# A change to a kernel

A Trainium2 kernel in Tile for eight cores. Each change is traced through the code before it is run; then its result is given, and at the end why.

## The inputs

From the reference program:

~~~python
D_MODEL = 1024
BATCH = 1
SEQ = 1024
DEPTH = 1
N_NSA_HEADS = 8
N_KV_HEADS = 2
GQA_GROUP = N_NSA_HEADS // N_KV_HEADS
HEAD_DIM = 64
NSA_WIDTH = N_NSA_HEADS * HEAD_DIM
KV_WIDTH = N_KV_HEADS * HEAD_DIM
N_BRANCHES = 3
N_GATES = N_BRANCHES * N_NSA_HEADS
CMP_BLOCK = 32
CMP_STRIDE = 16
CMP_HIDDEN = 4 * HEAD_DIM
SLC_BLOCK = 64
SLC_TOPK = 16
N_LOCAL_BLOCKS = 2
WINDOW = 512
Q_BLOCK = 128
GMLP_WIDTH = D_MODEL - NSA_WIDTH
N_GMLP_GROUPS = 8
GMLP_GROUP_DIM = GMLP_WIDTH // N_GMLP_GROUPS
GMLP_CHUNK = 128
IN_WIDTH = NSA_WIDTH + 6 * KV_WIDTH + N_GATES + 2 * GMLP_WIDTH
D_FF = ((8 * D_MODEL + 3 * 256 - 1) // (3 * 256)) * 256
N_BUCKETS = 32
REL_MAX_DISTANCE = 128
RMS_EPS = 1e-6
LN_EPS = 1e-5
kernel_name = "nsa_gmlp_parallel_hybrid"
gather_blocks = jax.vmap(jax.vmap(lambda blocks, ix: blocks[ix]))
_drawn_inputs = setup_float32
def setup_float32(seed: int = 0) -> dict:
    key = jax.random.key(0)
    ks = jax.random.split(key, 20)
    f32 = jnp.float32
    L = DEPTH
    def nrm(k, shape, scale):
        return jax.random.normal(k, shape, f32) * scale
    def gain(k, shape):
        return 1.0 + 0.05 * jax.random.normal(k, shape, f32)
    return {
        "x": nrm(ks[0], (BATCH, SEQ, D_MODEL), 1.0),
        "rel_bias": nrm(ks[1], (N_BUCKETS, N_NSA_HEADS), 0.5),
        "norm_mix_pre": gain(ks[2], (L, D_MODEL)),
        "norm_mix_post": gain(ks[3], (L, D_MODEL)),
        "norm_ffn_pre": gain(ks[4], (L, D_MODEL)),
        "norm_ffn_post": gain(ks[5], (L, D_MODEL)),
        "w_in": nrm(ks[6], (L, D_MODEL, IN_WIDTH), D_MODEL ** -0.5),
        "cmp_pos_k": nrm(ks[7], (L, CMP_BLOCK, HEAD_DIM), 0.1),
        "cmp_w1_k": nrm(ks[8], (L, CMP_BLOCK * HEAD_DIM, CMP_HIDDEN), (CMP_BLOCK * HEAD_DIM) ** -0.5),
        "cmp_w2_k": nrm(ks[9], (L, CMP_HIDDEN, HEAD_DIM), CMP_HIDDEN ** -0.5),
        "cmp_pos_v": nrm(ks[10], (L, CMP_BLOCK, HEAD_DIM), 0.1),
        "cmp_w1_v": nrm(ks[11], (L, CMP_BLOCK * HEAD_DIM, CMP_HIDDEN), (CMP_BLOCK * HEAD_DIM) ** -0.5),
        "cmp_w2_v": nrm(ks[12], (L, CMP_HIDDEN, HEAD_DIM), CMP_HIDDEN ** -0.5),
        "gmlp_ln_g": gain(ks[13], (L, GMLP_WIDTH)),
        "gmlp_ln_b": nrm(ks[14], (L, GMLP_WIDTH), 0.02),
        "gmlp_w_s": nrm(ks[15], (L, N_GMLP_GROUPS, GMLP_CHUNK, GMLP_CHUNK), GMLP_CHUNK ** -0.5),
        "gmlp_b_s": gain(ks[16], (L, N_GMLP_GROUPS, GMLP_CHUNK)),
        "w_out": nrm(ks[17], (L, D_MODEL, D_MODEL), D_MODEL ** -0.5),
        "w_gate_up": nrm(ks[18], (L, D_MODEL, 2 * D_FF), D_MODEL ** -0.5),
        "w_down": nrm(ks[19], (L, D_FF, D_MODEL), D_FF ** -0.5),
    }
def setup_float32(seed=0):
    import zlib
    import numpy as np
    out = dict(_drawn_inputs(seed))
    spreads = {}
    factors = {'cmp_pos_k': 8.0, 'gmlp_ln_b': 6.888}
    for name, (base, spread) in spreads.items():
        noise = np.random.default_rng([zlib.crc32(name.encode()), seed]).standard_normal(out[name].shape)
        drawn = base * np.exp(spread * noise) if base else spread * noise
        out[name] = jnp.asarray(drawn.astype(out[name].dtype))
    for name, factor in factors.items():
        out[name] = (out[name] * factor).astype(out[name].dtype)
    return out
def setup_inputs():
    return {k: jnp.asarray(v).astype(jnp.bfloat16) for k, v in setup_float32(0).items()}
~~~

## The kernel

This version passes the check below. Lines that stand in the diff are not repeated here, as marked.

~~~python
import math
import numpy as np
import ml_dtypes
import concourse.bass as bass
from concourse import mybir
from concourse.replica_groups import PhysicalAddress, get_dma_mask_from_physical, logical_to_physical_core_id
ACT = mybir.ActivationFunctionType
OP = mybir.AluOpType
AX = mybir.AxisListType
BF = mybir.dt.bfloat16
F32 = mybir.dt.float32
PSUM = bass.MemoryType.PSUM
DRAM = bass.MemoryType.DRAM
ALL = [list(range(8))]
NEG = -1e30
def input_shard_spec():
    return {
        "x": (None, ("core_a", "core_b", "hbm"), None),
        "rel_bias": (None, ("core_a", "core_b", "hbm")),
    }
def _bucket(d):
    n = np.maximum(d, 0)
    nf = np.maximum(n, 16).astype(np.float32)
    large = 16 + (np.log(nf / np.float32(16)) / np.float32(math.log(8.0)) * np.float32(16)).astype(np.int32)
    return np.where(n < 16, n, np.minimum(large, 31))
def _consts():
    eye = np.eye(128, dtype=np.float32)
    anti63 = np.zeros((128, 64), np.float32)
    for p in range(63):
        anti63[p, 62 - p] = 1
    oh = np.zeros((128, 128), np.float32)
    b = _bucket(np.arange(128))
    for n in range(128):
        oh[b[n], n] += 1
        oh[31, n] -= 1
    oh[32] = 1
    ohr = oh[:, ::-1]
    misc = np.concatenate([eye, eye[:, ::-1], anti63, oh, ohr], 1).astype(ml_dtypes.bfloat16)
# ... lines 39 to 45 stand in the diff
    V, S, G, T, SY = nc.vector, nc.scalar, nc.gpsimd, nc.tensor, nc.sync
    x_d = ins["x"][0]
    w_in = ins["w_in"][0]
    c_misc, c_e8 = _consts()
    misc_d = nc.inline_tensor(c_misc, "c_misc")
    e8_d = nc.inline_tensor(c_e8, "c_e8")
    with tc.sbuf_pool(name="sb", bufs=1) as P, tc.psum_pool(name="ps", bufs=2) as Q, \
            tc.tile_pool(name="dr", bufs=1, space=DRAM) as D, tc.manual_schedule():
        def sb(name, shape, dt=BF, **kw):
            return P.tile(shape, dt, name=name, **kw)
        def psA(dt=F32):
            return Q.tile([128, 1024], F32, name="psA", tag="A", bufs=2)
        def psB(shape=(128, 512), dt=F32, tag="B"):
            return Q.tile(list(shape), dt, name="ps" + tag, tag=tag, bufs=2 if tag == "B" else 1)
        def mm(o, l, r, start=True, stop=True):
            return T.matmul(o, l, r, start=start, stop=stop)
        def load(dst, src, after=None, eng=SY):
            d = eng.dma_start(dst, src)
            if after is not None:
                tc.add_manual_dep(d.ins, after.ins.name,
                                  mybir.DependencyInfo(mybir.DependencyClass.Sync, mybir.DependencyReason.DATA),
                                  reason="bulk load behind an exchange")
            return d
# ... lines 69 to 87 stand in the diff
        warm = sb("warm", [128, 128])
        V.memset(warm[:], 0.0)
        mhalf = sb("mhalf", [128, 1], F32)
        G.memset(mhalf[:], -0.5)
        tl = sb("tl", [33, 20])
        G.memset(tl[:], 0.0)
        G.memset(tl[32:33, 0:8], NEG)
        G.memset(tl[32:33, 19:20], NEG)
        edge = sb("edge", [128, 128])
        G.memset(edge[:], 0.0)
        G.affine_select(out=edge[:], in_=edge[:], pattern=[[-1, 128]], compare_op=OP.is_gt, fill=NEG, base=0,
                        channel_multiplier=1)
        def spin(n, ps):
            for _ in range(n):
                mm(ps[:, 0:512].rearrange("p (a b) -> p a b", a=4), warm[:], warm[:].unsqueeze(1).to_broadcast([128, 4, 128]))
        wps = psB(tag="F")
        spin(7, wps)
        junk = sb("junk", [128, 1024], tag="junk")
        ss = sb("ss", [128, 2], F32)
        S.activation(junk[:, 0:512], xt[:, 0:512], ACT.Square, scale=1 / 32, accum_out=ss[:, 0:1])
        V.scalar_tensor_tensor(junk[:, 512:1024], xt[:, 512:1024], 1 / 1024, xt[:, 512:1024], OP.mult, OP.mult,
                               accum_out=ss[:, 1:2])
        rs = sb("rs", [128, 1], F32)
        def rstd(dst, s2, eps=1e-6):
            V.scalar_tensor_tensor(dst, s2[:, 0:1], eps, s2[:, 1:2], OP.add, OP.add)
            G.tensor_tensor(dst, dst, mhalf[:], OP.pow)
        rstd(rs[:], ss)
        pg = psB((128, 16), BF)
        T.transpose(pg[:], gp[:], ident[0:16, 0:16])
        g8 = sb("g8", [128, 16], F32)
        V.tensor_copy(g8[:], pg[:])
        xs = sb("xs", [128, 1024], tag="xs")
        V.tensor_scalar(xs[:], xt[:], rs[:], None, OP.mult)
        spin(3, wps)
        v2 = sb("v2", [128, 8, 134], tag="v2")
        G.memset(v2[:, :, 64:65], 1.0)
        G.memset(v2[:, :, 129:134], 1.0)
# ... lines 125 to 137 stand in the diff
        transp(xT, xs, g8[:, 0:8])
        V.tensor_copy(tl[0:32, 8:9], tab[:])
        V.tensor_copy(tl[0:32, 18:19], tab[:])
        pw = psB(tag="B")
        mm(pw[0:16, 0:128], tl[:, 0:16], oh)
        mm(pw[32:36, 0:128], tl[:, 16:20], ohr)
        wfs = sb("wfs", [36, 128])
        V.tensor_copy(wfs[0:16], pw[0:16, 0:128])
        V.tensor_copy(wfs[32:36], pw[32:36, 0:128])
        wf = D.tile([16, 128], BF, name="wf")
        wr = D.tile([4, 128], BF, name="wr")
        SY.dma_start(wr[:], wfs[32:36])
        SY.dma_start(wf[:], wfs[0:16])
        hk = sb("hk", [128, 2, 128])
        SY.dma_start(hk[:, 0, :], bass.AP(wr.tensor, 256, [[1, 128], [1, 128]]))
        SY.dma_start(hk[:, 1, :], bass.AP(wr.tensor, 128, [[1, 128], [1, 128]]))
        cb = sb("cb", [63, 1024])
        SY.dma_start(cb[:], bass.AP(wf.tensor, 1, [[16, 63], [1, 1024]]))
        posr = sb("posr", [32, 128])
        load(posr[:, 0:64], ins["cmp_pos_k"][0], eng=S)
# ... lines 158 to 165 stand in the diff
        recQ = sb("recQ", [128, 2, 8, 128])
        recK = sb("recK", [128, 8, 128])
        c2 = sb("c2", [128, 2, 1040])
        rv = sb("rv", [128, 8, 134])
        lo, hi = slice(0, 64), slice(64, 128)
        V.memset(recQ[hi, 0], 0.0)
        V.memset(recQ[lo, 1], 0.0)
        spin(2, wps)
        pk = psB((128, 2, 128), tag="V")
        for t, c in enumerate((768, 1024)):
            for k in range(8):
                mm(pk[:, t, :], wA[:, k, c:c + 128], xT[:, k, :], k == 0, k == 7)
        ck = sb("ck", [128, 2, 128])
        V.tensor_copy(ck[:], pk[:])
        for t, dst in enumerate((lo, hi)):
            for g, src in enumerate((lo, hi)):
                V.tensor_copy(tk[dst, g * 4:g * 4 + 4, :], ck[src, t, :].unsqueeze(1).to_broadcast([64, 4, 128]))
        tq4 = tq[:].rearrange("p (t e) f -> p t e f", e=2)
        for t in range(2):
            pq = psA()[:, 0:256].rearrange("p (h f) -> p h f", h=2)
            for h in range(2):
                for k in range(8):
                    c = (t * 2 + h) * 128
                    mm(pq[:, h, :], wA[:, k, c:c + 128], xT[:, k, :], k == 0, k == 7)
            for e, src in enumerate((lo, hi)):
                for dst in (lo, hi):
                    o = tq4[dst, t * 2:t * 2 + 2, e, :]
                    if t:
                        S.mul(o, pq[src], 0.125)
                    else:
                        V.tensor_scalar(o, pq[src], 0.125, None, OP.mult)
        with tc.collective(replica_groups=ALL, shared_outs=[recQ[:], recK[:], c2[:], rv[:]], sems=3) as cc:
            n0 = cc.remote_dma_broadcast_einops(recK[:], tk[:], remote_sem=cc.sems[0], rearrange="R p S f -> S p R f")
            for br, rows in enumerate((lo, hi)):
                n0 += cc.remote_dma_broadcast_einops(recQ[rows, br], tq[rows], remote_sem=cc.sems[0],
                                                     rearrange="R p S f -> S p R f")
            pc = psB((128, 2, 128))
            for t, c in enumerate((512, 640)):
                for k in range(8):
                    mm(pc[:, t, :], wA[:, k, c:c + 128], xT[:, k, :], k == 0, k == 7)
            cv = sb("cv", [128, 2, 128])
# ... lines 207 to 213 stand in the diff
            for k in range(8):
                mm(pv[:, 0, 128:256], xT[:, k, :], wA[:, k, 1152:1280], k == 0, k == 7)
            for k in range(8):
                mm(pv[:, 1, 0:24], xT[:, k, :], wA[:, k, 1280:1304], k == 0, k == 7)
            gt = sb("gt", [128, 24], F32)
            S.activation(gt[:], pv[:, 1, 0:24], ACT.Tanh, scale=0.5)
            for b in range(2):
                dst = v2[:, :, b * 65:b * 65 + 64].rearrange("p (g r) d -> p g r d", g=2)
                src = pv[:, 0, b * 128:(b + 1) * 128].rearrange("p (g d) -> p g d", g=2)
                for g in range(2):
                    S.copy(dst[:, g], src[:, g, :].unsqueeze(1).to_broadcast([128, 4, 64]))
            V.tensor_scalar(v2[:, :, 130:133], gt[:].rearrange("p (h b) -> p h b", b=3), 0.5, 0.5, OP.mult, OP.add)
            n1 = 0
            for half, off in ((lo, 16), (hi, 0)):
                for kv in range(2):
                    n1 += cc.remote_dma_broadcast_einops(
# ... lines 230 to 236 stand in the diff
        w1 = {}
        w2 = {}
        for n in "kv":
            w1[n] = sb("w1" + n, [128, 16, 256], tag="w1" + n)
            src = ins["cmp_w1_" + n][0].rearrange("(b p d) h -> b d p h", b=2, p=16)
            for b in range(2):
                load(w1[n][b * 64:(b + 1) * 64], src[b], trig_c)
            w2[n] = sb("w2" + n, [128, 2, 64])
# ... lines 245 to 260 stand in the diff
        def load_gu(c, after):
            w = FW[c]
            wt = sb(f"wgu{c}", [128, 2, 8, w], tag=("wgu0", "wgu1", "wgu2", "wgu3", "wB", "w1v")[c])
            load(wt[:, 0], wgu[:, :, c * 512:c * 512 + w], after)
            load(wt[:, 1], wgu[:, :, 2816 + c * 512:2816 + c * 512 + w], after)
            wg.append(wt[:, 0])
            wu.append(wt[:, 1])
        for c in range(2):
            load_gu(c, trig_c)
        pp = psB((64, 64), BF)
        T.transpose(pp[:, 0:32], posr[:, 0:64], ident[0:32, 0:32])
# ... lines 272 to 277 stand in the diff
        def gproj_a(c):
            pu = psB(tag="F")
            for k in range(8):
                mm(pu[:], xT[:, k, :], wB[:, k, c - 1304:c - 792], k == 0, k == 7)
            xu = sb(f"xu{c}", [128, 512], tag=f"sg{int(c > 1304)}")
            sq = sb(f"xq{c}", [128, 512], F32, tag="junk" if c == 1304 else "xs")
            S.copy(xu[:], pu[:])
            S.activation(sq[:], pu[:], ACT.Square)
            G.tensor_scalar(sq[:], sq[:], 0.044715, 1.0, OP.mult, OP.add)
            G.tensor_tensor(sq[:], sq[:], xu[:], OP.mult)
            gx[c] = xu, sq
        def gproj_b(c):
            S.activation(gx[c][1][:], gx[c][1][:], ACT.Tanh, scale=math.sqrt(2 / math.pi))
        def gproj_c(c):
            xu, sq = gx[c]
            if c == 1304:
                V.scalar_tensor_tensor(zu[:], sq[:], 1.0, xu[:], OP.add, OP.mult)
                return
            V.scalar_tensor_tensor(sq[:], sq[:], 1.0, xu[:], OP.add, OP.mult)
            bst = sb("bst", [128, 6], F32)
            mv = sb("mv", [128, 2], F32)
            lr = sb("lr", [128, 1], F32)
            V.bn_stats(bst[:], sq[:])
            V.bn_aggr(mv[:], bst[:])
            G.tensor_scalar(lr[:], mv[:, 1:2], 4e-5, None, OP.add)
            G.tensor_tensor(lr[:], lr[:], mhalf[:], OP.pow)
            gx["ln"] = mv, lr
        def gproj_d():
            mv, lr = gx["ln"]
# ... lines 307 to 316 stand in the diff
                            channel_multiplier=1)
        def spatial_a2():
            pws = psB((128, 8, 128), BF, tag="F")
            for g in range(8):
                T.transpose(pws[:, g, :], wsr[:, g, :], ident)
# ... lines 322 to 336 stand in the diff
        kc = sb("kc", [64, 64])
        osw = sb("osw", [128, 8, 64], F32, tag="h1a")
        oc = sb("oc", [128, 8, 64], F32)
        oall = sb("oall", [128, 8, 64])
        LU = [[1, 0], [(0, 7)], [(1, 7)], [(0, 6)], [(1, 6)], [(0, 5)], [(1, 5)], [(0, 4)], [(1, 4)], [3], [2]]
        groups = ((0, 2), (5, 8), (2, 5))
        def count(br, i):
            return i + 1 if br == 0 else min(i, 4) + 1
        blocks = []
        for u, parts in enumerate(LU):
            for part in parts:
                for br, i in ([part] if isinstance(part, tuple) else [(0, part), (1, part)]):
                    blocks += [(u, br, i, n) for n in range(count(br, i))]
        chunks = [blocks[o:o + 4] for o in range(0, len(blocks), 4)]
        def logits_q(A, o, br, i):
            cnt = count(br, i)
            near = min(2, cnt)
            def qk(n, start, stop):
                mm(A[:, o + n * 128:o + (n + 1) * 128], recQ[:, br, i, :], recK[:, i - n, :], start, stop)
            for n in range(2, cnt):
                cut = br == 1 and n == 4
                qk(n, True, not cut)
                if cut:
                    mm(A[:, o + 512:o + 640], edge[:], ident, False, True)
            mm(A[:, o:o + near * 128], anti, hk[:, 0:near, :].rearrange("p n f -> p (n f)"), True, False)
            for n in range(near):
                qk(n, False, n == near - 1)
        def rowmaxes(u):
            A = psA()
            o = 0
            for part in LU[u]:
                if isinstance(part, tuple):
                    br, i = part
                    logits_q(A, 0, br, i)
                    V.tensor_reduce(negm[:, i, br:br + 1], A[:, 0:count(br, i) * 128], AX.X, OP.max, negate=True)
                    return
                step = 512 if part == 2 else (part + 1) * 128
                for br in range(2):
                    logits_q(A, o + br * step, br, part)
                V.tensor_reduce(negm[:, part, :],
                                A[:, o:o + 2 * step].rearrange("p (b f) -> p b f", b=2)[:, :, 0:(part + 1) * 128],
                                AX.X, OP.max, negate=True)
                o += 2 * step
        PT_ = {}
        def logits_k(c):
            t = psB()
            s = 0
            bl = chunks[c]
            while s < len(bl):
                _, br, i, _ = bl[s]
                e = s
                while e < len(bl) and bl[e][1:3] == (br, i):
                    e += 1
                m = e - s
                mm(t[:, s * 128:e * 128].rearrange("p (n f) -> p n f", n=m), negm[:, i, br:br + 1].to_broadcast([128, 128]),
                   ident.unsqueeze(1).to_broadcast([128, m, 128]), True, False)
                for k in range(s, e):
                    n = bl[k][3]
                    r = t[:, k * 128:(k + 1) * 128]
                    if n < 2:
                        mm(r, hk[:, n, :], anti, False, False)
                    if br == 1 and n == 4:
                        mm(r, ident, edge[:], False, False)
                    mm(r, recK[:, i - n, :], recQ[:, br, i, :], False, k == e - 1)
                s = e
            PT_[c] = sb("PT", [128, 4, 128], tag="PT", bufs=4)
            w = len(bl)
            S.activation(PT_[c][:, 0:w, :], t[:, 0:w * 128].rearrange("p (n f) -> p n f", n=w), ACT.Exp)
        av = {}
        def values(c):
# ... lines 407 to 418 stand in the diff
                    V.tensor_tensor(den[:, 0:m], den[:, 0:m], rv[:, g0:g1, 131:133], OP.mult)
                    ob = sb("ob", [128, 3, 2, 64], F32, tag="ob", bufs=2)
                    V.tensor_tensor(ob[:, 0:m], a[:, 0:m, :, 0:64],
                                    den[:, 0:m].unsqueeze(3).to_broadcast([128, m, 2, 64]), OP.mult)
# ... lines 423 to 429 stand in the diff
            V.tensor_copy(c2[hi, :, 1024:1040], pos[:, :, 16:32])
        def comp_b(kv):
            if kv == 0:
                cx["hp"] = psB((128, 4, 64), tag="F")
            n = "kv"[kv]
            blk = c2[:, kv, 16:1040].rearrange("p (c f) -> p c f", f=16)
            for t in range(2):
                for p in range(16):
                    mm(cx["hp"][:, kv * 2 + t, :], w1[n][:, p, t * 128:(t + 1) * 128], blk[:, :, p], p == 0, p == 15)
        def comp_c():
            hp = cx["hp"]
            hb = sb("hb", [128, 4, 63], F32, tag="junk")
            bias = sb("hbias", [128, 4], F32)
            V.tensor_copy(bias[:], hp[:, :, 63])
            V.tensor_tensor(hb[:], hp[:, :, 0:63], bias[:].unsqueeze(2).to_broadcast([128, 4, 63]), OP.add)
            sq = sb("sq", [128, 4, 63], F32, tag="zn")
            G.tensor_tensor(sq[:], hb[:], hb[:], OP.mult)
            G.tensor_scalar(sq[:], sq[:], 0.044715, 1.0, OP.mult, OP.add)
            G.tensor_tensor(sq[:], sq[:], hb[:], OP.mult)
            cx["hb"], cx["sq"] = hb, sq
        def comp_d():
            S.activation(cx["sq"][:], cx["sq"][:], ACT.Tanh, scale=math.sqrt(2 / math.pi))
            cx["hg"] = sb("hg", [128, 4, 63])
            V.scalar_tensor_tensor(cx["hg"][:], cx["sq"][:], 1.0, cx["hb"][:], OP.add, OP.mult)
        def comp_e():
            hg = cx["hg"]
            pc = psB((64, 2, 64), tag="F")
            for t in range(2):
                mm(pc[:, 0, 0:63], w2["k"][:, t, :], hg[:, t, :], t == 0, t == 1)
            for t in range(2):
                mm(pc[0:63, 1, :], hg[:, 2 + t, :], w2["v"][:, t, :], t == 0, t == 1)
            V.tensor_scalar(kc[:, 0:63], pc[:, 0, 0:63], 0.5, None, OP.mult)
            V.tensor_scalar(vc[:, 0:64], pc[0:63, 1, :], 0.5, None, OP.mult)
        def cb_a():
            Ac = psB((128, 8, 64), tag="F")
            for i in range(8):
                mm(Ac[:, i, 0:63], recQ[lo, 0, i, :], kc[:, 0:63], True, False)
                mm(Ac[:, i, 0:63], cb[:, i * 128:(i + 1) * 128], anti63, False, True)
            V.tensor_reduce(negc[:], Ac[:, :, 0:63], AX.X, OP.max, negate=True)
            V.memset(negc[0:31, 0:1], 0.0)
        def cb_b():
            At = psA()
            cx["PTc"] = sb("PTc", [63, 8, 128], tag="t2")
            for h in range(2):
                cols = slice(h * 512, h * 512 + 512)
                mm(At[0:63, cols].rearrange("p (n f) -> p n f", n=4), kc[:, 0:63], recQ[lo, 0, h * 4:h * 4 + 4, :], True, False)
                mm(At[0:63, cols], anti63, cb[:, cols], False, False)
            for i in range(8):
                mm(At[0:63, i * 128:(i + 1) * 128], negc[:, i:i + 1].to_broadcast([128, 63]), ident, False, i % 4 == 3)
            S.activation(cx["PTc"][:].rearrange("p n f -> p (n f)"), At[0:63, :], ACT.Exp)
        def cb_c():
            a = psA().rearrange("p (g f) -> p g f", g=2)[:, :, 0:260].rearrange("p g (n d) -> p g n d", n=4)
            for i in range(8):
                mm(a[:, i // 4, i % 4, :], cx["PTc"][:, i, :], vc[:])
            den = sb("denc", [128, 2, 4], F32)
            V.tensor_scalar(den[:], a[:, :, :, 64], 1e-30, None, OP.max)
            V.reciprocal(den[:], den[:])
            V.tensor_tensor(den[:], den[:], rv[:, :, 130].rearrange("p (g n) -> p g n", g=2), OP.mult)
            V.tensor_tensor(oc[:].rearrange("p (g n) d -> p g n d", g=2), a[:, :, :, 0:64],
                            den[:].unsqueeze(3).to_broadcast([128, 2, 4, 64]), OP.mult)
# ... lines 490 to 501 stand in the diff
                    done += 1
                logits_k(c)
            if c >= 2:
# ... lines 505 to 516 stand in the diff
        def oproj(ks, last):
# ... lines 518 to 552 stand in the diff
                mm(wps2[:, 0:512], warm[:], t[:])
        spin(6, wps2)
# ... lines 555 to 577 stand in the diff
            nt = 4 if c < 5 else 2
            w = nt * 128
            pg_, pu_ = psB(), psB(tag="VF"[c % 2])
            for ps_, ww in ((pg_, wg[c]), (pu_, wu[c])):
                for t in range(nt):
                    for k in range(8):
                        mm(ps_[:, t * 128:(t + 1) * 128], ww[:, k, t * 128:(t + 1) * 128], hT[:, k, :], k == 0, k == 7)
            sg = sb("sg", [128, 512], tag=f"sg{c % 2}")
            S.activation(sg[:, 0:w], pg_[:, 0:w], ACT.Silu)
            V.tensor_tensor(aTs[c // 2][:, c % 2 * 4:c % 2 * 4 + nt, :].rearrange("p t f -> p (t f)"), sg[:, 0:w], pu_[:, 0:w], OP.mult)
# ... lines 588 to 595 stand in the diff
            for arm in tc.SwitchCoreId([mybir.EngineType.Pool, mybir.EngineType.SP], n=128):
                rank = arm.logical % 8
                phys = [logical_to_physical_core_id(arm.logical - rank + q, arm.node_id_4) for q in range(8)]
                if rank:
                    root = PhysicalAddress.from_phys(phys[0], node_id=arm.node_id_4)
                    for h in range(2):
                        cc.remote_dma(ya[:, rank, H[h]], yo[h][:], remote_sem=cc.sems[h], pid=root.pnc,
                                      routing_id=root.rid,
                                      dma_engine_mask=get_dma_mask_from_physical(phys[rank], phys[0]))
                else:
                    cc.wait_entry_barrier(synchronizes=[ya[:]])
                    total = sum(get_dma_mask_from_physical(p, phys[0]).bit_count() for p in phys[1:])
                    for h in range(2):
                        cc.wait_inc(cc.sems[h], total, acquire=[ya[:, :, H[h]]])
                    for h in range(2):
                        SY.dma_start(o3[:, 0, H[h]], yo[h][:])
                    for h in range(2):
                        SY.dma_start(o3[:, 1:8, H[h]], ya[:, 1:8, H[h]])
~~~

## The check

Each version is built for the chip and then run in the instruction-level simulator with its race detector on. The run must end, and the outputs must be finite and agree with the reference within bounds. A version can fail by a data race, a semaphore race, a deadlock, NaN or inf, wrong values, a read of memory that it has not written, or a refusal by the build. The simulator fills memory that was never written with NaN and refuses most reads of bytes that still belong to an earlier tile. Tile gives a tile its slot at its first write; tiles of one tag take their slots in the order in which the code first writes them, while other ready work may be reordered; a deadlock over slots is found when the kernel is built.

## Change 1, to the kernel above

~~~diff
--- before.py
+++ after.py
@@ -39,7 +39,10 @@
     e8 = np.zeros((8, 512), np.float32)
     for g in range(8):
         e8[g, g * 64:(g + 1) * 64] = 1
-    return misc, e8.astype(ml_dtypes.bfloat16)
+    sel = np.zeros((8, 384), np.float32)
+    for g in range(3):
+        sel[g, g * 128:(g + 1) * 128] = 1
+    return misc, np.concatenate([e8, sel], 1).astype(ml_dtypes.bfloat16)
 def kernel(tc, ins, outs):
     nc = tc.nc
     out = outs[0]
@@ -69,19 +72,20 @@
         xt = sb("xt", [128, 1024])
         load(xt[:], x_d)
         misc = sb("misc", [128, 576])
-        load(misc[:], misc_d[:], eng=S)
-        nc.scalar.preload_act_table(ACT.Exp)
+        load(misc[:, 0:128], misc_d[:, 0:128], eng=S)
         ident, anti, anti63 = misc[:, 0:128], misc[:, 128:256], misc[0:63, 256:319]
         oh, ohr = misc[0:33, 320:448], misc[0:33, 448:576]
         tab = sb("tab", [32, 1])
         gp = sb("gp", [16, 128])
-        load(gp[0:8, :], ins["norm_mix_pre"][0].rearrange("(k p) -> k p", p=128))
-        load(gp[8:16, :], ins["norm_ffn_pre"][0].rearrange("(k p) -> k p", p=128))
+        load(gp[0:8, :], ins["norm_mix_pre"][0].rearrange("(k p) -> k p", p=128), eng=S)
+        load(gp[8:16, :], ins["norm_ffn_pre"][0].rearrange("(k p) -> k p", p=128), eng=S)
+        nc.scalar.preload_act_table(ACT.Exp)
         load(tab[:], ins["rel_bias"][:, :], eng=S)
         wA = sb("wA", [128, 8, 1304], tag="wA")
         wB = sb("wB", [128, 8, 1024], tag="wB")
         w_in3 = w_in.rearrange("(k p) c -> p k c", p=128)
         load(wA[:, :, 768:1152], w_in3[:, :, 768:1152])
+        load(misc[:, 128:576], misc_d[:, 128:576])
         load(wA[:, :, 0:512], w_in3[:, :, 0:512])
         load(wA[:, :, 512:768], w_in3[:, :, 512:768])
         load(wA[:, :, 1152:1304], w_in3[:, :, 1152:1304])
@@ -125,13 +129,14 @@
         vc = sb("vc", [63, 65])
         G.memset(vc[:, 64:65], 1.0)
         xT = sb("xT", [128, 8, 128], tag="xT")
-        def transp(dst, src, gains):
+        def transp(dst, src, gains, both=False):
             for h in range(2):
                 pt = psB((128, 4, 128), BF, tag="BV"[h])
                 for k in range(4):
                     T.transpose(pt[:, k, :], src[:, (h * 4 + k) * 128:(h * 4 + k + 1) * 128], ident)
-                if h == 0:
-                    V.tensor_tensor(dst[:, 0:4], pt[:], gains[:, 0:4].unsqueeze(2).to_broadcast([128, 4, 128]), OP.mult)
+                if h == 0 or both:
+                    hs_ = slice(h * 4, h * 4 + 4)
+                    V.tensor_tensor(dst[:, hs_], pt[:], gains[:, hs_].unsqueeze(2).to_broadcast([128, 4, 128]), OP.mult)
                 else:
                     for k in range(4):
                         S.mul(dst[:, 4 + k, :], pt[:, k, :], gains[:, 4 + k:5 + k])
@@ -158,8 +163,13 @@
         load(posr[:, 64:128], ins["cmp_pos_v"][0], eng=S)
         bs = sb("bs", [8, 128])
         load(bs[:], ins["gmlp_b_s"][0], eng=S)
-        e8 = sb("e8", [8, 512])
+        e8 = sb("e8", [8, 896])
         load(e8[:], e8_d[:], eng=S)
+        grow = sb("grow", [3, 1024], tag="wgu1")
+        load(grow[0:1], ins["norm_mix_post"][0:1, :], eng=S)
+        load(grow[1:2], ins["norm_ffn_post"][0:1, :], eng=S)
+        load(grow[2:3, 0:512], ins["gmlp_ln_g"][0:1, :], eng=S)
+        load(grow[2:3, 512:1024], ins["gmlp_ln_b"][0:1, :], eng=S)
         tq = sb("tq", [128, 8, 128], tag="h1a")
         tk = sb("tk", [128, 8, 128], tag="h1b")
         t2 = sb("t2", [128, 2, 8, 128], tag="t2")
@@ -207,7 +217,7 @@
             V.tensor_copy(cv[:], pc[:])
             for dst in (lo, hi):
                 for g, src in enumerate((lo, hi)):
-                    V.tensor_copy(t2[dst, :, g * 4:g * 4 + 4, :], cv[src].unsqueeze(2).to_broadcast([64, 2, 4, 128]))
+                    trig_c = V.tensor_copy(t2[dst, :, g * 4:g * 4 + 4, :], cv[src].unsqueeze(2).to_broadcast([64, 2, 4, 128]))
             pv = psB((128, 2, 256), tag="F")
             for k in range(8):
                 mm(pv[:, 0, 0:128], xT[:, k, :], wA[:, k, 896:1024], k == 0, k == 7)
@@ -230,7 +240,6 @@
                         c2[half, kv, off:off + 1024].rearrange("p (r f) -> p r f", r=8), t2[half, kv],
                         remote_sem=cc.sems[1], rearrange="R p S f -> S p R f")
             n2 = cc.remote_dma_broadcast_einops(rv[:], v2[:], remote_sem=cc.sems[2], rearrange="R p S f -> S p R f")
-            trig_c = cc.last_trigger
             cc.wait_inc(cc.sems[0], n0, acquire=[recQ[:], recK[:]])
             cc.wait_inc(cc.sems[1], n1, acquire=[c2[:]])
             cc.wait_inc(cc.sems[2], n2, acquire=[rv[:]])
@@ -245,16 +254,10 @@
             load(w2[n][:], ins["cmp_w2_" + n][0].rearrange("(t p) d -> p t d", p=128), trig_c)
         load(wB[:, :, 512:1024], w_in3[:, :, 1816:2328], trig_c)
         load(wB[:, :, 0:512], w_in3[:, :, 1304:1816], trig_c)
-        lng = sb("lng", [128, 2, 512], tag="lng")
-        load(lng[:, 0, :], ins["gmlp_ln_g"][0:1, :].partition_broadcast(128), trig_c)
-        load(lng[:, 1, :], ins["gmlp_ln_b"][0:1, :].partition_broadcast(128), trig_c)
         wsr = sb("wsr", [128, 8, 128], tag="wsr")
         load(wsr[:], ins["gmlp_w_s"][0].rearrange("g t s -> t g s"), trig_c)
         wo = sb("wo", [128, 8, 1024], tag="wo")
         load(wo[:], ins["w_out"][0].rearrange("(k p) c -> p k c", p=128), trig_c)
-        gpost = sb("gpost", [128, 2, 1024])
-        load(gpost[:, 0, :], ins["norm_mix_post"][0:1, :].partition_broadcast(128), trig_c)
-        load(gpost[:, 1, :], ins["norm_ffn_post"][0:1, :].partition_broadcast(128), trig_c)
         wgu = ins["w_gate_up"][0].rearrange("(k p) c -> p k c", p=128)
         FW = [512] * 5 + [256]
         wg, wu = [], []
@@ -272,6 +275,17 @@
         T.transpose(pp[:, 32:64], posr[:, 64:128], ident[0:32, 0:32])
         pos = sb("pos", [64, 2, 32])
         V.tensor_copy(pos[:], pp[:].rearrange("p (k f) -> p k f", k=2))
+        gpost = [sb(f"gpost{n}", [128, 1024]) for n in range(2)]
+        lng = [sb(f"lng{n}", [128, 512]) for n in range(2)]
+        for n in range(2):
+            pr = psA()
+            for h in range(2):
+                mm(pr[:, h * 512:h * 512 + 512], e8[0:3, 512 + n * 128:640 + n * 128], grow[:, h * 512:h * 512 + 512])
+            (S.copy if n == 0 else V.tensor_copy)(gpost[n][:], pr[:])
+        for n in range(2):
+            pr = psB(tag="VF"[n])
+            mm(pr[:], e8[0:3, 768:896], grow[:, n * 512:n * 512 + 512])
+            S.copy(lng[n][:], pr[:])
         zu = sb("zu", [128, 512], tag="ob1")
         zv = sb("zv", [128, 512], tag="ob0")
         gx = {}
@@ -307,10 +321,11 @@
             sq = gx[1816][1]
             zn = sb("zn", [128, 512], tag="zn")
             V.tensor_scalar(zn[:], sq[:], mv[:, 0:1], lr[:], OP.subtract, OP.mult)
-            G.tensor_tensor(zn[:], zn[:], lng[:, 0, :], OP.mult)
-            G.tensor_tensor(zv[:], zn[:], lng[:, 1, :], OP.add)
+            G.tensor_tensor(zn[:], zn[:], lng[0][:], OP.mult)
+            G.tensor_tensor(zv[:], zn[:], lng[1][:], OP.add)
         wsT = sb("wsT", [128, 8, 128])
-        mixed = sb("mixed", [128, 1024], tag="h1b")
+        mixA = sb("mixA", [128, 512], tag="h1b")
+        mixG = sb("mixG", [128, 512])
         mT = sb("mT", [128, 8, 128])
         def spatial_a():
             G.affine_select(out=wsr[:], in_=wsr[:], pattern=[[0, 8], [-1, 128]], compare_op=OP.is_ge, fill=0.0, base=0,
@@ -322,15 +337,15 @@
             S.copy(wsT[:], pws[:])
         def spatial_b():
             psv = psB(tag="F")
-            mm(psv[:], bs[:], e8[:], True, False)
+            mm(psv[:], bs[:], e8[:, 0:512], True, False)
             for g in range(8):
                 sl = slice(g * 64, (g + 1) * 64)
                 mm(psv[:, sl], wsT[:, g, :], zv[:, sl], False, g == 7)
-            V.scalar_tensor_tensor(mixed[:, 512:1024], psv[:], 0.5, zu[:], OP.mult, OP.mult)
+            V.scalar_tensor_tensor(mixG[:], psv[:], 0.5, zu[:], OP.mult, OP.mult)
         def spatial_c():
             pm = psB((128, 4, 128), BF, tag="F")
             for k in range(4):
-                T.transpose(pm[:, k, :], mixed[:, 512 + k * 128:512 + (k + 1) * 128], ident)
+                T.transpose(pm[:, k, :], mixG[:, k * 128:(k + 1) * 128], ident)
             S.copy(mT[:, 4:8, :], pm[:])
         negm = sb("negm", [128, 8, 2])
         negc = sb("negc", [128, 8])
@@ -407,12 +422,15 @@
             for k, (_, br, i, n) in enumerate(chunks[c]):
                 g0, g1 = next(g for g in groups if g[0] <= i < g[1])
                 if g0 not in av:
-                    av[g0] = psB((128, 3, 2, 65), tag="V")
+                    av[g0] = psB((128, 3, 2, 65), tag="F" if g0 == 0 else "V")
                 cnt = count(br, i)
                 mm(av[g0][:, i - g0, br, :], PT_[c][:, k, :], rv[:, i - n, br * 65:br * 65 + 65], n == 0, n == cnt - 1)
                 if n == cnt - 1 and br == 1 and i == {0: 0, 5: 5, 2: 2}[g0]:
                     m = g1 - g0
                     a = av[g0]
+                    if g0 == 5:
+                        a = sb("avs", [128, 3, 2, 65], F32, tag="wgu3")
+                        S.copy(a[:], av[g0][:])
                     den = sb("den", [128, 3, 2], F32, tag="den", bufs=2)
                     V.tensor_scalar(den[:, 0:m], a[:, 0:m, :, 64], 1e-30, None, OP.max)
                     V.reciprocal(den[:, 0:m], den[:, 0:m])
@@ -423,7 +441,7 @@
                     eng = V if g0 == 2 else G
                     eng.tensor_tensor(osw[:, g0:g1, :], ob[:, 0:m, 0, :], ob[:, 0:m, 1, :], OP.add)
                     if g0 == 2:
-                        V.tensor_tensor(oall[:, g0:g1, :], osw[:, g0:g1, :], oc[:, g0:g1, :], OP.add)
+                        cx["o"] = V.tensor_tensor(oall[:, g0:g1, :], osw[:, g0:g1, :], oc[:, g0:g1, :], OP.add)
         cx = {}
         def comp_a():
             V.tensor_copy(c2[lo, :, 1024:1040], pos[:, :, 0:16])
@@ -490,12 +508,14 @@
         def cb_d():
             G.tensor_tensor(oall[:, 5:8, :], osw[:, 5:8, :], oc[:, 5:8, :], OP.add)
             G.tensor_tensor(oall[:, 0:2, :], osw[:, 0:2, :], oc[:, 0:2, :], OP.add)
-        fill = {3: [comp_a], 5: [lambda: comp_b(0)], 6: [lambda: comp_b(1), comp_c], 7: [comp_d],
-                8: [lambda: gproj_a(1816)], 9: [spatial_a, comp_e, lambda: gproj_b(1816)], 10: [cb_a, lambda: gproj_c(1816)],
-                11: [cb_b, gproj_d, lambda: gproj_a(1304)], 12: [spatial_a2], 13: [lambda: gproj_b(1304), cb_c, cb_d],
-                14: [lambda: gproj_c(1304)], 16: [spatial_b], 18: [spatial_c]}
+        fill = {3: [comp_a], 4: [lambda: comp_b(0)], 5: [lambda: comp_b(1), comp_c], 6: [comp_d],
+                7: [lambda: gproj_a(1816), spatial_a], 8: [comp_e, lambda: gproj_b(1816)],
+                9: [lambda: gproj_c(1816), lambda: gproj_a(1304)], 10: [cb_a, gproj_d],
+                11: [cb_b, lambda: gproj_b(1304)], 12: [spatial_a2, lambda: gproj_c(1304)], 13: [cb_c, cb_d],
+                15: [spatial_b], 17: [spatial_c]}
         done = 0
-        for c in range(len(chunks) + 2):
+        def step(c):
+            nonlocal done
             if c < len(chunks):
                 while done < min(len(LU), chunks[c][-1][0] + 2):
                     rowmaxes(done)
@@ -505,12 +525,16 @@
                 values(c - 2)
             for f in fill.get(c, ()):
                 f()
-        mx3 = mixed[:, 0:512].rearrange("p (r d) -> p r d", r=8)
-        with tc.collective(replica_groups=ALL, shared_outs=[mixed[:]], sems=1) as cc:
+        for c in range(14):
+            step(c)
+        with tc.collective(replica_groups=ALL, shared_outs=[mixA[:]], sems=1) as cc:
+            for c in range(14, len(chunks) + 2):
+                step(c)
             (s0,) = cc.sems
-            n0 = cc.remote_dma_broadcast_einops(mx3, oall[:], remote_sem=s0, rearrange="R p S f -> S p R f")
-            trig_o = cc.last_trigger
-            cc.wait_inc(s0, n0, acquire=[mixed[:, 0:512]])
+            n0 = cc.remote_dma_broadcast_einops(mixA[:].rearrange("p (r d) -> p r d", r=8), oall[:], remote_sem=s0,
+                                                rearrange="R p S f -> S p R f")
+            trig_o = cx["o"]
+            cc.wait_inc(s0, n0, acquire=[mixA[:]])
         for c in range(2, 6):
             load_gu(c, trig_o)
         po = [psA(), psA()]
@@ -518,35 +542,41 @@
             for n in range(2):
                 for k in ks:
                     mm(po[n][:, 0:512], mT[:, k, :], wo[:, k, n * 512:(n + 1) * 512], k == 4, last and k == ks[-1])
+        nc.scalar.preload_act_table(ACT.Sqrt)
         oproj((4, 5, 6, 7), False)
         wps = psB(tag="V")
         spin(4, wps)
         pm = psB((128, 4, 128), BF, tag="F")
         for k in range(4):
-            T.transpose(pm[:, k, :], mixed[:, k * 128:(k + 1) * 128], ident)
+            T.transpose(pm[:, k, :], mixA[:, k * 128:(k + 1) * 128], ident)
         S.copy(mT[:, 0:4, :], pm[:])
         oproj((0, 1, 2, 3), True)
         junk = sb("junk2", [128, 1024], tag="junk")
         H = (slice(0, 512), slice(512, 1024))
+        eps = sb("eps", [128, 1], F32)
+        V.memset(eps[:], 1e-6)
         def sumsq(src, dst, h):
             S.activation(junk[:, H[h]], src, ACT.Square, scale=1 / 32, accum_out=dst[:, h:h + 1])
+        def rstd2(dst, s2, bias):
+            S.activation(dst, s2[:, 1:2], ACT.Sqrt, bias=bias)
+            V.reciprocal(dst, dst)
         def postnorm(ps, gain, resid, dst, name, between):
             ssn = sb("ss" + name, [128, 2], F32)
-            sumsq(ps[0][:, 0:512], ssn, 0)
-            sumsq(ps[1][:, 0:512], ssn, 1)
+            b0 = sb("b0" + name, [128, 1], F32)
+            tmp = [sb(f"tmp{name}{h}", [128, 512], tag=("t2", "zn")[h]) for h in range(2)]
+            for h in range(2):
+                sumsq(ps[h][:, 0:512], ssn, h)
+                V.tensor_tensor(tmp[h][:], ps[h][:, 0:512], gain[:, H[h]], OP.mult)
+                if h == 0:
+                    V.tensor_tensor(b0[:], ssn[:, 0:1], eps[:], OP.add)
             rn = sb("rs" + name, [128, 1], F32)
-            rstd(rn[:], ssn)
-            tmp = [sb(f"tmp{name}{h}", [128, 512], tag=("t2", "zn")[h]) for h in range(2)]
-            S.mul(tmp[1][:], ps[1][:, 0:512], rn[:])
-            V.scalar_tensor_tensor(tmp[0][:], ps[0][:, 0:512], rn[:], gain[:, H[0]], OP.mult, OP.mult)
-            V.tensor_tensor(dst[0][:], tmp[0][:], resid[0], OP.add)
-            between(0)
-            V.tensor_tensor(tmp[1][:], tmp[1][:], gain[:, H[1]], OP.mult)
-            V.tensor_tensor(dst[1][:], tmp[1][:], resid[1], OP.add)
-            between(1)
+            rstd2(rn[:], ssn, b0[:])
+            for h in range(2):
+                V.scalar_tensor_tensor(dst[h][:], tmp[h][:], rn[:], resid[h], OP.mult, OP.add)
+                between(h)
         h1 = [sb("h1_0", [128, 512], tag="h1a"), sb("h1_1", [128, 512], tag="ob1")]
         ss3 = sb("ss3", [128, 2], F32)
-        postnorm(po, gpost[:, 0, :], [xt[:, h] for h in H], h1, "2", lambda h: sumsq(h1[h][:], ss3, h))
+        postnorm(po, gpost[0], [xt[:, h] for h in H], h1, "2", lambda h: sumsq(h1[h][:], ss3, h))
         wps2 = psB(tag="B")
         def spin_on(t, n):
             for _ in range(n):
@@ -555,23 +585,26 @@
         spin_on(h1[0], 3)
         spin_on(h1[1], 4)
         rs3 = sb("rs3", [128, 1], F32)
-        rstd(rs3[:], ss3)
+        b03 = sb("b03", [128, 1], F32)
+        V.tensor_tensor(b03[:], ss3[:, 0:1], eps[:], OP.add)
+        rstd2(rs3[:], ss3, b03[:])
         nc.scalar.preload_act_table(ACT.Silu)
         hs = sb("hs", [128, 1024], tag="xs")
         for h in range(2):
             V.tensor_scalar(hs[:, H[h]], h1[h][:], rs3[:], None, OP.mult)
         hT = sb("hT", [128, 8, 128], tag="xT")
-        transp(hT, hs, g8[:, 8:16])
+        transp(hT, hs, g8[:, 8:16], True)
         spin(2, wps2)
         wdt = [sb("wd0", [128, 10, 1024], tag="wA"), sb("wd1", [128, 4, 1024], tag="w1k"),
                sb("wd2", [128, 8, 1024], tag="wo")]
         def wd(t):
             return wdt[0][:, t] if t < 10 else wdt[1][:, t - 10] if t < 14 else wdt[2][:, t - 14]
-        for t0, t1_ in ((0, 4), (4, 10), (10, 14), (14, 18), (18, 22)):
-            n = 0 if t0 < 10 else 1 if t0 < 14 else 2
-            o = (0, 10, 14)[n]
-            load(wdt[n][:, t0 - o:t1_ - o],
-                 ins["w_down"][0, t0 * 128:t1_ * 128, :].rearrange("(t p) d -> p t d", p=128), trig_o)
+        for h in range(2):
+            for t0, t1_ in ((0, 10), (10, 14), (14, 22)):
+                n = 0 if t0 < 10 else 1 if t0 < 14 else 2
+                o = (0, 10, 14)[n]
+                load(wdt[n][:, t0 - o:t1_ - o, H[h]],
+                     ins["w_down"][0, t0 * 128:t1_ * 128, H[h]].rearrange("(t p) d -> p t d", p=128), trig_o)
         aTs = [sb(f"aT{n}", [128, 8, 128], tag="aT", bufs=3) for n in range(3)]
         pd = [psA(), psA()]
         for c in range(6):
@@ -588,8 +621,9 @@
         for n in range(2):
             for t in range(22):
                 mm(pd[n][:, 0:512], aTs[t // 8][:, t % 8, :], wd(t)[:, n * 512:(n + 1) * 512], t == 0, t == 21)
+        nc.scalar.preload_act_table(ACT.Sqrt)
         yo = [sb("yo0", [128, 512], tag="ob0"), sb("yo1", [128, 512], tag="xs")]
-        postnorm(pd, gpost[:, 1, :], [t[:] for t in h1], yo, "4", lambda h: None)
+        postnorm(pd, gpost[1], [t[:] for t in h1], yo, "4", lambda h: None)
         ya = sb("ya", [128, 8, 1024], tag="wgu0")
         with tc.collective(replica_groups=ALL, shared_outs=[ya[:]], sems=2) as cc:
             o3 = out[0].rearrange("(r p) f -> p r f", p=128)
~~~

### Trace

1. Hunks in order.
   - `_consts`: `e8` grows from 512 to 896 columns, with `sel` as three one-hot row selectors.
   - Loads: `misc` comes in two parts, the `gp` loads move to queue S, and the Exp preload moves down.
   - `transp` gains `both`.
   - `grow` [3,1024] takes tag `wgu1`.
   - `trig_c` becomes the last `t2` copy on V.
   - The broadcast loads of `lng` and `gpost` become matmuls through psA, V and F.
   - `mixed` splits into `mixA` (tag h1b) and `mixG`.
   - `av[0]` moves to tag F, and `avs` takes tag `wgu3`.
   - The `fill` table moves, and the second collective opens before step 14.
   - `trig_o` becomes `cx["o"]`.
   - `postnorm` and `rs3` use Sqrt plus reciprocal, with tiles `eps`, `b0` and `b03`.
   - `w_down` loads by column half.

2. Constants. `sel` is (8,384) with row g set on columns g*128 to g*128+127, so the concatenation is (8,896), matching `sb("e8", [8, 896])`. For n=0, `e8[0:3, 512:640]` is row 0 all ones; for n=1, 640:768 is row 1; 768:896 is row 2. The matmul has K=3, M=128, N=512, so each output is one bank. Row 0 gives `norm_mix_post`, row 1 `norm_ffn_post`, and row 2's halves the LN gain and bias. All three rows of `grow` are fully loaded, so no NaN is multiplied by zero. `spatial_b` now takes `e8[:, 0:512]`. Values agree.

3. `misc` halves. Columns 0:128 feed `ident`. The rest, `load(misc[:, 128:576], ...)`, is traced before `mm(pw..., oh)` and `hk`'s use with `anti`. Those reads get their waits from tracked dependencies, and 128+448=576 leaves no gap.

4. Slot of `wgu1`. Is there a cycle? `grow` is first written by S-queue loads. `load_gu(1, trig_c)` writes the next tile of that tag in code order before the matmuls that read `grow`. So the SY load must wait for six matmuls that come later in the code: four for `gpost`, two for `lng`. These need `e8` and `grow` (S-queue loads), slots in psA, V and F, and earlier PE work. Earlier PE work needs `wA`, `xT` and `posr`, all loaded before the blocked SY load or on S. Behind `wgu1` on SY stand only the later `load_gu` and `w_down` loads, which no matmul of `grow` needs. The graph has no cycle. The stated rule keeps order only within the tag and lets other ready work go ahead, so PE can release `grow`. What `tc.manual_schedule()` does to a global order is not printed; a strictly global order would jam here. This stays the main risk.

5. PSUM slots. A takes 4 banks, B 2, V 1, F 1: eight, unchanged. F sequence: `wps`, `pv`, the `lng` bias tile, `av[0]`, `hp`, then the rest. Blocks: i=1 gives 2+2 and i=0 gives 1+1, so six; the last is in chunk 1, hence `values(1)` at step 3. `hp` first appears in `comp_b(0)` at step 4, after `av[0]`'s last read in code. Later F users in the steps are step 7 `pu`, 8 `pc`, 9 `pu`, 10 `Ac`, 12 `pws`, 15 `psv`, 17 `pm`; each is emptied in its own call, and `hp` in step 5. On V, `av[5]` opens in `values(1)` after the `lng` tile; `av[2]` opens only at i=4, after `S.copy(a[:], av[g0][:])`. No two live tiles share a bank.

6. `avs`. It holds 390 fp32, 1560 bytes, in a 16384-byte slot. It is read by V in the same call, and `load_gu(3, trig_o)` comes after all steps. `S.copy` from PSUM to SBUF is legal for ScalarE.

7. Step order of the new `fill`. Cumulative blocks are 6, 19, 31, 42, 52, 60, 66, giving 17 chunks and steps 0 to 18. Group 5 ends at block 41, chunk 10, step 12; `cb_d` at step 13 reads `osw[5:8]` after it, and `oc` from `cb_c` just before. `comp_e` (8) precedes `cb_a` (10). `comp_c`'s `hb` in tag junk is last read at step 6, before `xq1304` at step 9. Its `sq` in tag zn is done at step 6, before `zn` at step 10. `zu` (12), `zv` (10) and `wsT` (12) precede `spatial_b` (15). Group 2 ends in chunk 16, step 18, so `cx["o"]` exists before `trig_o = cx["o"]`.

8. Early second collective. Could a peer write `mixA` while `tk` still occupies h1b? `tk`'s accessors include its broadcast, and the slot must be released first. With `mixG` split off, nothing local writes `mixA`, and all eight ranks fill its eight 64-column parts. `cc.wait_inc(s0, n0, acquire=[mixA[:]])` precedes the transposes. The count n0 still comes from the call itself.

9. Changed triggers. `trig_c` no longer puts bulk loads behind the exchange. The order it dropped was about bandwidth; data order comes from each tile's own accesses. `wgu4` in `wB` still follows the gproj matmuls, and `wgu5` in `w1v` follows `comp_b(1)`. The three `w_down` ranges by two halves cover rows 0–22 tiles and 1024 columns.

10. `postnorm`. `b0 = ss0 + eps`, then Sqrt(ss1 + b0) with a [128,1] fp32 bias, then reciprocal: the same rstd as before. `V.tensor_tensor(tmp[h][:], ps[h]..., gain...)` has one PSUM input, which the Trainium skill's PSUM page allows. ScalarE and VectorE both read bank `ps[h]`; Tile's bank tracking serialises them. The Silu table follows the last Sqrt of `rs3`, and Sqrt is preloaded again after the last Silu. The Trainium skill's ScalarE page gives a measured Sqrt error of 58 ULP on [1,2), harmless in bf16.

11. Space, bytes per partition padded to 32.
   - Weights: wA 20864, wB 16384, w1k/w1v 16384, w2 512, wo 16384, wgu0–3 65536, wsr 2048: 138112.
   - Exchange: recQ 4096, recK 2048, c2 4160, rv 2144, h1a/h1b 4096, t2 4096, v2 2144: 22784, total 160896.
   - xt 2048, misc 1152, junk 2048, xs 2048, xT 2048, cb 2048, hk 512, e8 1792, warm/edge/gp/wfs/posr/bs 1536, ck/cv 1024: 16256, total 177152.
   - gpost 4096, lng 2048, ob0/ob1 2048, sg 2048, zn 1024, wsT 2048, mT 2048, mixG 1024, oc 2048, oall 1024, PT 4096, ob 3072, aT 6144, hg 512: 33280, total 210432.
   - Small tiles: tab, mhalf, ss, rs 128; tl, g8 128; vc 160; gt 96; pos, kc 256; bst, mv, lr 96; negm, negc 64; den 64; hbias, denc 64; eps and nine norm scalars 320: 1376.
   - Total 211808 against about 208 KiB. It fits by about 1,000 bytes, since `grow` and `avs` borrow slots. The skill gives the limit only as approximate.

12. Weighing. No data or semaphore order is lost in the printed lines, and values and shapes agree. The riskiest new access is the read of `grow` traced after `load_gu(1)`. It is closed by `load(grow[0:1], ..., eng=S)` and by nothing on PE needing the SY queue behind that load. The narrow space margin comes second. The forecast is a pass, with a slot deadlock at the build as the likeliest failure.

Verdict before the run: it passes the check (chance of passing: 70 in 100).

### Result

The version passed the check.

## Why change 1 passed

A near version deadlocked:

~~~text
concourse.bass_interp.DeadlockException: Deadlock detected!
Tile psV_873 (needed by I-874, InstMatmult from kernel.py::64) is waiting for a slot of tag 'V' of pool 'ps' (bufs=1); all of that tag's slots are held by psV_513.
Tile avs_864 (needed by I-865, InstTensorCopy from kernel.py::433) is waiting for a slot of tag 'junk' of pool 'sb' (bufs=1); all of that tag's slots are held by xq1304_757.
If the tiles on a line above must be live at the same time, raise bufs= for their tag or give some of them another tag.
Core 0, ins I-867, InstTensorScalarPtr from kernel.py::435 deadlocked waiting for instruction I-865, InstTensorCopy from kernel.py::433 to complete in instruction I-867
[cut]
~~~

From that version to this one:

~~~diff
--- before.py
+++ after.py
@@ -430,5 +430,5 @@
                     a = av[g0]
                     if g0 == 5:
-                        a = sb("avs", [128, 3, 2, 65], F32, tag="junk")
+                        a = sb("avs", [128, 3, 2, 65], F32, tag="wgu3")
                         S.copy(a[:], av[g0][:])
                     den = sb("den", [128, 3, 2], F32, tag="den", bufs=2)
~~~

The most easily broken place is the slot of `avs`, which must be free when `values(10)` writes it. The blocks run 6, 19, 31, 42, so group 5 ends at block 41, in chunk 10, and `S.copy(a[:], av[g0][:])` is traced at step 12. In each step `values(c - 2)` comes before the `fill` calls.

The near version gave `avs` the tag "junk". `xq1304` had taken that slot at step 9, and its last reader is the V instruction in `gproj_c(1304)`, in the fill of step 12, later in the code than `values(10)`. The message shows I-865 waiting for `xq1304_757`, and I-867, the `den` operation, waiting for I-865. The release of `xq1304` needs that V instruction of `gproj_c(1304)`, which stands behind I-867 in V's code order, and this closes the cycle. `psV_873`, likely `av[2]`, waits for `psV_513`, likely `av[5]`, which that copy would have freed.

With `tag="wgu3"` the only other printed user of the slot is `load_gu(3, trig_o)`, traced after all the steps. `avs` is thus the first tenant and waits for no release. The deciding rule, from the message and the check's text: a tile takes its slot at its first write and, when all of that tag's slots are held (here bufs=1), waits until a holder is released. The near version failed at the build, so no program reached a chip.

The trace in hindsight. Step 6 decided it: `avs` is read in the same call, and `load_gu(3, trig_o)` follows every step. It did not ask whether an earlier tile still held the slot, the fault of the near version, although step 7 had placed `xq1304` at step 9. The trace's main risk was `grow` instead.

Step 4 has a false claim: behind `wgu1` on SY "stand only the later `load_gu` and `w_down` loads". The stores `SY.dma_start(o3...)` also stand there; no `grow` matmul needs them. Step 4 also counts `xT` among the tiles that are loaded, though `transp` computes it. Step 12's "nothing on PE needing the SY queue behind that load" is too broad: the later FFN matmuls read `wgu2` and the `w_down` tiles, whose loads stand behind it, but none of those matmuls is needed to release `grow`.

The pass settles the `grow` cycle and the space doubt of step 11, whose sum 211808 recounts exactly. Step 4 left the global order open; step 8 leaned on the builder for when peers may write h1b.

To carry over. When a new scratch tile borrows a tag, find the tile that holds the slot at its first write, and check that the holder's last reader does not queue, on the same engine, behind an instruction that needs the new tile.
